# A change to a kernel

A Trainium2 kernel in raw Bass. Each change is traced through the code before it is run; then its result is given, and at the end why.

## The inputs

From the reference program:

~~~python
D_MODEL = 1024
BATCH = 1
SEQ = 256
DEPTH = 2
CTX_LEN = 256
GRID_W = 64
MLA_HEADS = 8
MLA_NOPE = 64
MLA_ROPE = 32
MLA_V = 64
MLA_QK = MLA_NOPE + MLA_ROPE
Q_LORA = 768
KV_LORA = 256
NA_HEADS = 8
NA_DIM = 64
NA_KH = 8
NA_KW = 16
D_FF = 4 * D_MODEL
N_BRANCH = 2
ROPE_BASE = 10000.0
ROPE_PAIRS = MLA_ROPE // 4
EPS = 1e-6
Q_BLOCK = 128
OFF_CQ = N_BRANCH * D_MODEL
OFF_CKV = OFF_CQ + Q_LORA
OFF_KR = OFF_CKV + KV_LORA
OFF_NA = OFF_KR + MLA_ROPE
IN_COLS = OFF_NA + 3 * NA_HEADS * NA_DIM
N_MEM = 256
GROUP_WIDTH = 512
D_MIX = 4 * GROUP_WIDTH
NORM_EPS = 1e-6
RET_HEADS = 4
RET_HEAD_DIM = 128
RET_CHUNK = 128
SSD_HEADS = 8
SSD_HEAD_DIM = 64
SSD_GROUPS = 2
SSD_STATE = 128
SSD_CONV = 4
SSD_CHUNK = 128
SSD_BC = SSD_GROUPS * SSD_STATE
SSD_CONV_DIM = GROUP_WIDTH + 2 * SSD_BC
SSD_NORM_GROUP = GROUP_WIDTH // SSD_GROUPS
DT_MIN = 1e-3
DT_MAX = 1e-1
A_INIT_MIN = 1.0
A_INIT_MAX = 16.0
SB_HEADS = 4
SB_HEAD_DIM = 128
SB_BLOCK = 128
MEM_HEADS = 4
MEM_HEAD_DIM = 128
def setup_inputs(seed=0):
    out = dict(first_inputs(seed))
    for name, value in second_inputs(seed + 1).items():
        if name != "x":
            out[name + "_2"] = value
    return out
def setup_inputs(seed=0):
    import zlib
    import numpy as np
    out = dict(_drawn_inputs(seed))
    spreads = {}
    factors = {'g_qa': 8.0,
     'g_mla_q': 8.0,
     'g_mla_k': 8.0,
     'g_na_q': 8.0,
     'g_na_k': 8.0,
     'rpb': 8.0,
     'pre_norm_g_2': 2.781,
     'post_norm_g_2': 4.782,
     'conv_b_2': 4.294,
     'd_skip_2': 200.0,
     'ssd_norm_g_2': 18.338,
     'mem_norm_g_2': 8.0}
    for name, (base, spread) in spreads.items():
        noise = np.random.default_rng([zlib.crc32(name.encode()), seed]).standard_normal(out[name].shape)
        drawn = base * np.exp(spread * noise) if base else spread * noise
        out[name] = jnp.asarray(drawn.astype(out[name].dtype))
    for name, factor in factors.items():
        out[name] = (out[name] * factor).astype(out[name].dtype)
    return out
~~~

## The kernel

This version passes the check below. Parts that the changes do not touch are left out, as marked.

~~~python
from contextlib import ExitStack
import numpy as np
import concourse.bass as bass
from concourse import mybir
F32 = mybir.dt.float32
ALU = mybir.AluOpType
ACT = mybir.ActivationFunctionType
AXX = mybir.AxisListType.X
P = 128
D, L, T, TC = 1024, 2, 256, 256
KT = D // P
TT = T + TC
QL, KVL, NH, NOPE, ROPE, VD = 768, 256, 8, 64, 32, 64
# ... lines 14 to 22 left out
AHEAD = 3
VALUES_AT = (1, 4, 5)
QUAD = (0, 2, 1, 3)
LINE = 128
HALF = 8
# ... lines 28 to 31 left out
FILL_FROM, FILL_STEPS = (34, 18), (4, 2)
# ... lines 33 to 39 left out
GROUP = 3
# ... lines 41 to 52 left out
(O_RQ, O_RK, O_RV, O_RG, O_XBC, O_Z, O_DT, O_SQ, O_SK, O_SV, O_SG, O_MQ, O_MG, _) = np.cumsum(
    [0, 512, 512, 512, 512, 1024, 512, 8, 512, 512, 512, 512, 512, 512]).tolist()
def weight_entries():
    out = []
    late = [2 * FIRST]
    def add(key, src, l, k0, nk, cols):
        out.append((key, src, l, k0, nk, cols))
        if l == 0 and src != "w_ada":
            for _ in range(AFTER.get((key[0], *key[2:]), 0)):
# ... lines 62 to 162 left out
def ring_slots(chunks):
    out, small, held, big, pairs = [], {}, [], {}, {}
    for i, (entries, _) in enumerate(chunks):
# ... lines 166 to 191 left out
def columns(sizes):
    at, out = 0, {}
    for name, n in sizes:
        out[name] = (at, at + n)
        at += n
    return out, at
PARAMS, NPARAMS = columns([
# ... lines 199 to 201 left out
CONST, NCONST = columns([("ident", P), ("ones", P), ("pair", P), ("rot", P), ("half", 2), ("eps", 1), ("one", 1),
# ... lines 203 to 205 left out
def program(nc, dram, numbers):
    chunks, place = weight_chunks()
    ctx = ExitStack()
    with ctx:
        def sb(name, shape):
            return ctx.enter_context(nc.sbuf_tensor(name, shape, F32))
        sems, count, seen, rings, turn, freed = {}, {}, {}, {}, {}, {}
        def sem(name):
            if name not in sems:
                sems[name] = ctx.enter_context(nc.semaphore(name))
# ... lines 216 to 223 left out
        def event(name, *key):
            assert not numbers or (name, *key) in numbers, (name, *key)
            return sem(name), numbers.get((name, *key), 1)
        def buffers(ring_name, items):
            rings[ring_name], freed[ring_name] = items, [None] * len(items)
        def take(eng, ring_name, key, until, among=None):
            places = among or range(len(rings[ring_name]))
            s = places[turn.get((ring_name, among), 0) % len(places)]
            turn[ring_name, among] = turn.get((ring_name, among), 0) + 1
# ... lines 233 to 236 left out
            return rings[ring_name][s]
        def chunk_used(i, *a):
            return numbers.get(("chunk_used", i, *a), ("none",))
        def given(ring_name, key):
            return rings[ring_name][numbers.get(("slot", ring_name, key), 0)]
        def bank(key):
            return given("bank", key)
        buffers("bank", [ctx.enter_context(nc.psum_tensor(f"bank{i}", [P, 512], F32)) for i in range(BANKS)])
# ... lines 245 to 261 left out
        par = sb("par", [P, NPARAMS])
# ... lines 263 to 282 left out
        def part(name, shape, at):
            return nc.alloc_sbuf_tensor_at(name, shape, F32R, offset=at)
# ... lines 285 to 308 left out
        def splits_until(at, key, ahead, later):
# ... lines 310 to 316 left out
            return [(h // 2, h % 2) for h in range(at, end) if slots[h // 2][0] == 1 or (slots[h // 2][0] == 3 and h % 2 == 0)], end
# ... lines 318 to 327 left out
        def p(name, l=None):
            a, b = PARAMS[name]
            n = (b - a) // L if l is not None else b - a
            return par[:, a + (l or 0) * n:a + (l or 0) * n + n]
# ... lines 332 to 335 left out
        ident, ones, pair, eps, one = c("ident"), c("ones"), c("pair"), c("eps"), c("one")
# ... lines 337 to 358 left out
        at = 2048 + 2 * HALF
        conv_in = wide[:, at:at + 8 * T].rearrange("p (i t) -> p i t", i=8)
        at += 8 * T
        xbc = wide[:, at:at + 2048].rearrange("p (i t) -> p i t", i=8)
        at += 2048
        heads2, vals2 = {}, {}
        turned_at = at
        for name in ("rq", "rk", "sq", "sk", "mq", "memk"):
            heads2[name] = wide[:, at:at + 1024].rearrange("p (h t) -> p h t", h=4)
            at += 1024
        for name in ("rv", "sv", "memv", "xs"):
            vals2[name] = wide[:, at:at + 1024].rearrange("p (t e) -> p t e", t=2)
            at += 1024
        assert at <= 16384 + 2 * HALF
# ... lines 373 to 431 left out
        block = ctx.enter_context(nc.Block())
        @block.tensor
        def _(pe):
            used = {"chunk": -1, "open": set()}
            def next_bank(*key, until, among=None):
                return take(pe, "bank", key, until, among)
            def weights(*key):
                i, off, nk, w = place[key]
                if (i,) != used["chunk"]:
                    used["chunk"] = (i,)
                    pe.wait_ge(*event(loaded(i), i))
                used["open"].add((i,))
                slot = (small if slots[i][0] > 1 else ring)[:, slots[i][1], :]
                return slot[:, off:off + nk * w].rearrange("p (k w) -> p k w", k=nk)
            def split_weights(key):
                i, off, nk, w = place[key]
                piece = (i, half_of(key)) if slots[i][0] == 1 else (i,)
                if piece != used["chunk"]:
                    used["chunk"] = piece
                    pe.wait_ge(*event("w_lo", *piece))
                used["open"].add(piece)
                if slots[i][0] == 3:
                    both = small_hi[:, slots[i][3], :], small_lo[:, slots[i][1], :]
                else:
                    both = [w_parts[slots[i][3]][:, a, :] for a in range(2)]
                return [v[:, off:off + nk * w].rearrange("p (k w) -> p k w", k=nk) for v in both]
            def split_product(ps, w, k, hi, lo, nk):
                pe.matmul(ps, w[0][:, k, :], hi, start=k == 0, stop=False)
                pe.matmul(ps, w[0][:, k, :], lo, start=False, stop=False)
                return pe.matmul(ps, w[1][:, k, :], hi, start=False, stop=k == nk - 1)
            def split_linear(ps, key, hi, lo, ready):
                w = split_weights(key)
                nk = place[key][2]
                for k in range(nk):
                    if ready:
                        pe.wait_ge(*event(*ready, k))
                    mm = split_product(ps, w, k, hi[:, k, :], lo[:, k, :], nk)
                return mm
            def full(ins, *key, more=False):
                ins.then_inc(*signal("psum_full", *key))
                for piece in used["open"]:
                    seen[("chunk_used", *piece)] = ("psum_full", *key)
                if not more:
                    used["open"] = set()
            def half_full(ins, *key):
                i = place[key][0]
                ins.then_inc(*signal("half_used", *key))
                seen[("chunk_used", i)] = ("half_used", *key)
                used["open"].discard((i,))
            def linear(out, w, src, ready=None, first=True, last=True):
                nk = w.shape[1]
                for k in range(nk):
                    if ready:
# ... lines 485 to 492 stand in the diff
                    if k == n - 1 or n <= 2:
                        pe.wait_ge(*event("squared", name, l, k))
# ... lines 495 to 500 stand in the diff
                pe.matmul(ps[:, 0:T], ones, given("sq", (name, l, KT - 2))[:, cut[a]], start=True, stop=False)
                pe.wait_ge(*event("squared", name, l, KT - 1, a))
                mm = pe.matmul(ps[:, 0:T], ones, given("sq", (name, l, KT - 1))[:, cut[a]], start=False, stop=True)
                mm.then_inc(*signal("psum_full", "ss", name, l, a))
            def half_tile(done, n, a, hi, lo, *key):
                ps = next_bank(*key, n, a, until=(done, *key[1:], n, a))
                full(split_linear(ps[:, 0:T], (*key, n), hi[:, :, cut[a]], lo[:, :, cut[a]], None), *key, n, a,
                     more=(a, n) != (1, KT - 1))
            def closing_tiles(done, norm, nl, hi, lo, *key):
                half_tile(done, KT - 2, 0, hi, lo, *key)
                half_tile(done, KT - 1, 0, hi, lo, *key)
                half_tile(done, KT - 2, 1, hi, lo, *key)
                half_sum(norm, nl, 0)
                half_tile(done, KT - 1, 1, hi, lo, *key)
            def head_sum(name, i, l, w, among=None):
                if name in ("nq", "nk"):
                    return sum_squares((name, i), l, 1, w, pair)
                ps = next_bank("ss", (name, i), l, until=("rs_log", (name, i), l), among=among)
                s = given("sq", ((name, i), l, 0))
                pe.wait_ge(*event("squared", (name, i), l, 0))
                mm = pe.matmul(ps[0:QK, 0:w], ones[0:QK, 0:QK], s[0:QK, 0:w], start=True, stop=True)
                full(mm, "ss", (name, i), l)
            def rotate(key, rows, src, until, among=None):
                ps = next_bank(*key, until=until, among=among)
                mm = pe.matmul(ps[rows, 0:T], c("rot")[rows, rows], src, start=True, stop=True)
                full(mm, *key)
            def nv_tile(l, i, t):
                ps = next_bank("nv", l, i, t, until=("v_copied", "nv", l, i, t))
                for a in range(2):
                    w = split_weights(("nv", l, i, a))
                    for k in range(4):
                        hi, lo = (v[:, 4 * a + k, P * t:P * t + P] for v in (h_hi1, h_lo1))
                        pe.matmul(ps[:, 0:256], hi, w[0][:, k, :], start=4 * a + k == 0, stop=False)
                        pe.matmul(ps[:, 0:256], hi, w[1][:, k, :], start=False, stop=False)
                        mm = pe.matmul(ps[:, 0:256], lo, w[0][:, k, :], start=False, stop=4 * a + k == KT - 1)
                full(mm, "nv", l, i, t)
            def split_values(name, l, lw, i):
                banks = [next_bank(name, l, i, t, until=("v_copied", name, l, i, t)) for t in range(2)]
                for a in range(2):
                    w = split_weights((name, lw, i, a))
                    for t in range(2):
                        for k in range(4):
                            hi, lo = (v[:, 4 * a + k, P * t:P * t + P] for v in (h2_hi, h2_lo))
                            pe.matmul(banks[t][:, 0:256], hi, w[0][:, k, :], start=4 * a + k == 0, stop=False)
                            pe.matmul(banks[t][:, 0:256], hi, w[1][:, k, :], start=False, stop=False)
                            mm = pe.matmul(banks[t][:, 0:256], lo, w[0][:, k, :], start=False, stop=4 * a + k == KT - 1)
                        if a:
                            full(mm, name, l, i, t, more=t == 0)
                    if a == 0:
                        half_full(mm, name, lw, i, 0)
            def softmax_attention(tiles, per, between=None, beyond=None, fill=None):
                open_pair = []
                turn_banks = TURN_BANKS if per == 4 else LATE_BANKS[lw]
                def values_behind(j):
# ... lines 555 to 561 left out
                    if u % 4 == 3:
                        ps = next_bank(tiles[j][0], "Y", u // 4, until=("y_copied", tiles[j][0], u // 4), among=VALUE_BANKS)
                        value_pair(tiles[j], j // 4, ps, 0)
                        open_pair.append((tiles[j], j // 4, ps))
                for i in range(len(tiles) + AHEAD):
                    if i < len(tiles):
                        rows_apart = tiles[i][0][0][0] == "n"
                        for g, u, nk, score, _ in tiles[i:i + 1 + rows_apart] if not (rows_apart and i % 2) else []:
                            ps = next_bank(g, "S", u, until=("exp", g, u), among=turn_banks)
# ... lines 571 to 575 left out
                    if i >= AHEAD:
                        g, u, nk, _, _ = tiles[i - AHEAD]
                        pe.wait_ge(*event("probs", g, u))
                        ps = next_bank(g, "T", u, until=("probT", g, u), among=turn_banks)
                        for k in range(nk):
                            mm = pe.transpose(ps[:, P * k:P * k + P], given("prob", (g, u))[:, P * k:P * k + P], ident)
                        full(mm, g, "T", u)
                    if i > AHEAD:
                        values_behind(i - AHEAD - 1)
                    if fill:
                        fill(i)
                values_behind(len(tiles) - 1)
                if open_pair:
                    value_pair(*open_pair.pop(), 1)
            def one_value(tile):
                g, u, _, _, value = tile
                pe.wait_ge(*event("probT", g, u))
                ps = next_bank(g, "Y", u // 2, until=("mem_gated", g, u // 2), among=LATE_BANKS[lw])
                full(value(ps, u // 2), g, "Y", u // 2)
            def value_pair(tile, unit, ps, half):
                g, u, nk, _, value = tile
                if half == 0:
                    pe.wait_ge(*event("probT", g, u))
                mm = value(ps, u // 4, probT_pair[unit % 2], range(nk // 2 * half, nk // 2 * half + nk // 2))
                if half:
                    full(mm, g, "Y", u // 4)
            def modulation(l, j):
                pe.wait_ge(*event(f"ada_in{j}", j))
                ps = next_bank("ada", l, j, until=("ada_copied", l, j))
                for k in range(KT):
                    mm = pe.matmul(ps[0:2, 0:256], silc[:, 2, 2 * k:2 * k + 2], ada[:, j, k, :],
                                   start=k == 0, stop=k == KT - 1)
                mm.then_inc(*signal("psum_full", "ada", l, j))
            def turn_modulation(l, j):
                ps = next_bank("adaT", l, j, until=("mod", l, j))
                row = given("tmp", ("ada", l, j))
                pe.wait_ge(*event("ada_copied", l, j))
                for i in range(2):
                    mm = pe.transpose(ps[:, 2 * i:2 * i + 2], row[0:2, P * i:P * i + P], ident[0:2, 0:2])
                mm.then_inc(*signal("psum_full", "adaT", l, j))
            def first_norm():
                for n in range(4):
                    ps = next_bank("c_row", n, until=("c_row", n))
                    pe.wait_ge(*event("c_diag", n))
                    full(pe.matmul(ps[:, :], ones, c_diag[:, 512 * n:512 * n + 512], start=True, stop=True), "c_row", n)
                modulation(0, 4)
                modulation(0, 5)
                turn_modulation(0, 4)
                ps = next_bank("ss", "n1", 0, until=("rs_log", "n1", 0))
                for k in range(4):
                    pe.wait_ge(*event("squared", "n1", 0, k))
                    mm = pe.matmul(ps[:, 0:TT], ones, given("sq", ("n1", 0, k))[:, 0:TT], start=k == 0, stop=False)
                    mm.then_inc(*signal("square_summed", "n1", 0, k))
                turn_modulation(0, 5)
                pe.wait_ge(*event("square_used", "n1", 0, 5))
                pe.matmul(ps[:, 0:TT], ones, given("sq", ("n1", 0, 6))[:, 0:TT], start=False, stop=False)
                pe.wait_ge(*event("squared", "n1", 0, 7))
                full(pe.matmul(ps[:, 0:TT], ones, given("sq", ("n1", 0, 7))[:, 0:TT], start=False, stop=True), "ss", "n1", 0)
# ... lines 634 to 639 stand in the diff
                cw = TT - t0
                if l == 0:
                    pe.wait_ge(*event("silu_c"))
                    first_norm()
                banks = [next_bank("cq", l, i, until=(copied_by("cq", l), "cq", l, i)) for i in range(GROUP)]
                group_w = [split_weights(("cq", l, i)) for i in range(GROUP)]
                for k in range(KT):
                    if l and k == 6:
                        half_sum("n1", l, 1)
                    pe.wait_ge(*event("h_lo", "n1", l, k))
                    last = [split_product(banks[i][:, 0:cw], group_w[i], k, h_hi1[:, k, t0:TT], h_lo1[:, k, t0:TT], KT)
                            for i in range(GROUP)]
                    if l == 0 and k == 0:
                        turn_modulation(0, 1)
                    if l == 0 and k == 1:
                        modulation(0, 2)
                    if l == 0 and k == 2:
                        turn_modulation(0, 2)
                for i in range(GROUP):
                    full(last[i], "cq", l, i, more=i < GROUP - 1)
                def project(name, i, c0):
                    ps = next_bank(name, l, i, until=(copied_by(name, l), name, l, i))
                    full(split_linear(ps[:, 0:TT - c0], (name, l, i), h_hi1[:, :, c0:TT], h_lo1[:, :, c0:TT], None),
                         name, l, i)
                def project_heads(name, c0, behind=None):
                    for i in range(5):
                        if i < 4:
                            project(name, i, c0)
                        if i == 0 and behind:
                            behind()
                        if i and not (behind and i == 4):
                            head_sum(name, i - 1, l, TT - c0)
                def project_keys(behind=None):
                    for k in range(KT):
                        pe.wait_ge(*event("h_lo", "n1", l, len(streams(l)) - KT + k))
                    project("ckv", 0, 0)
                    if behind:
                        behind()
                    project("ckv", 1, 0)
                    ps = next_bank("kr", l, 0, until=("copied", "kr", l, 0))
                    full(split_linear(ps[0:QK, :], ("kr", l), h_hi1, h_lo1, None), "kr", l, 0)
                for i in range(GROUP, 6):
                    project("cq", i, t0)
                if l == 0:
                    project_keys()
                    sum_squares("cq", l, 6, cw)
                    sum_squares("ckv", l, 2, TT)
                    project_heads("nq", t0)
                else:
                    project_heads("nq", t0, lambda: sum_squares("cq", l, 6, cw))
                    project_keys(lambda: head_sum("nq", 3, l, cw))
                    sum_squares("ckv", l, 2, TT)
                project_heads("nk", 0)
# ... lines 693 to 703 left out
                def latent_values(t):
                    w = weights("uv", l)
                    ps = next_bank("mv", l, 0, t, until=("v_copied", "mv", l, 0, t), among=VALUE_BANKS if t == 3 else LATENT_BANKS)
# ... lines 707 to 712 left out
                def query_sum(i):
                    ps = next_bank("ss", ("mq", i), l, until=("rs_log", ("mq", i), l), among=QUERY_BANKS)
                    pe.wait_ge(*event("q_added", l, i))
                    mm = pe.matmul(ps[:, 0:cw], pair, given("sq", (("mq", i), l, 0))[:, 0:cw], start=True, stop=True)
                    full(mm, "ss", ("mq", i), l)
                for i in range(6):
                    g, part_of = divmod(i, 3)
                    by = ("q_added", l, 2 * g + 1) if part_of == 0 else ("roped", "mq", l, 4 * g + 2 * part_of - 1)
                    ps = next_bank("mq", l, i, until=by, among=QUERY_TILES[i])
                    w = split_weights(("uq", l, i))
                    for k in range(6):
                        if i == 0:
                            pe.wait_ge(*event("cq_lo", l, k))
                        mm = split_product(ps[:, 0:cw], w, k, cq_hi[k][:, t0:TT], cq_lo[:, k, t0:TT], 6)
# ... lines 727 to 741 left out
                        hd, qt = head_tile(gname, u)
                        a, r = rows(hd)
                        q = qcol + P * qt
                        if gname[:3] == "mla":
                            pe.wait_ge(*event("roped", "mq", l, u // 2))
                            pe.wait_ge(*event("k_ready", l, u // 2))
                        else:
                            pe.wait_ge(*event("normed", ("nk", 3), l, 0))
                        return pe.matmul(ps[:, 0:P * nk], qs[r, a, q:q + P], ks[r, a, 0:P * nk], start=True, stop=True)
                    def value(ps, pair, turned, ks):
                        for i, t in [(0, t) for t in range(4)] + ([(1, t) for t in range(4)] if gname[0] == "n" else []):
                            pe.wait_ge(*event("v_copied", "mv" if gname[0] == "m" else "nv", l, i, t))
                        for k in ks:
                            for a in range(2):
                                v = VD * (2 * pair + a)
                                mm = pe.matmul(ps[VD * a:VD * a + VD, 0:T], vs[:, k, v:v + VD],
                                               turned[:, a, k, :], start=k == 0, stop=k == nk - 1)
                        return mm
                    return [((gname, l), u, nk, score, value) for u in range(2 * NH)]
                h_hi, h_lo = h_hi2[l][:, :, t0:TT], h_parts[:, 1, :, t0:TT]
                gate_hi = h_hi1[:, :, t0:TT]
                b_hi, b_lo = b_high[l][:, :, t0:TT], b_parts[:, 1, :, t0:TT]
                def turn_tile(name, n, hi, lo, by, ready=None):
                    ps = next_bank(name, l, n, until=(by, name, l, n))
                    full(split_linear(ps[:, 0:cw], (name, l, n), hi, lo, ready if n == 0 else None), name, l, n)
                gate_bank = [None]
                def gate_step(i):
                    n, step = divmod(i - FILL_FROM[l], FILL_STEPS[l])
                    if not 0 <= n < KT:
                        return
                    if step == 0:
                        gate_bank[0] = next_bank("g1", l, n, until=("gate_exp", "g1", l, n), among=GATE_BANKS)
                    w = split_weights(("g1", l, n))
                    at = KT // FILL_STEPS[l]
                    for k in range(at * step, at * step + at):
                        if n == 0:
                            pe.wait_ge(*event("h_lo", "h", l, k))
                        mm = split_product(gate_bank[0][:, 0:cw], w, k, gate_hi[:, k, :], h_lo[:, k, :], KT)
                    if step == FILL_STEPS[l] - 1:
                        full(mm, "g1", l, n)
                softmax_attention([t for g in groups(l) for t in head_tiles(*g[0:7])], 4, between=last_values, fill=gate_step)
                for n in range(KT):
                    turn_tile("g2", n, gate_hi, h_lo, "gate_exp")
                    turn_tile("mo", n, b_hi, b_lo, "merged", ("b_lo", "y", l))
                    turn_tile("no", n, b_hi[:, 4:8, :], b_lo[:, 4:8, :], "merged", ("b_lo", "y4", l))
                banks = [next_bank("out", l, n, until=("x_attn", l, n)) for n in range(2)]
                weight = [split_weights(("out", l, n)) for n in range(2)]
                for k in range(KT):
                    pe.wait_ge(*event("b_lo", "yg", l, k))
                    last = [split_product(banks[n][:, 0:cw], weight[n], k, yg_hi[l][:, k, t0:TT], yg_lo[:, k, t0:TT], KT)
                            for n in range(2)]
                full(last[0], "out", l, 0, more=True)
                full(last[1], "out", l, 1)
                for n in range(2, KT if l else KT - 2):
# ... lines 796 to 802 stand in the diff
                    if g == 0:
                        banks = [next_bank("ff1", l, n, until=("relu", l, n)) for n in range(2)]
                        weight = [split_weights(("ff1", l, n)) for n in range(2)]
                        if l:
                            for k in range(KT):
                                pe.wait_ge(*event("h_lo", "n2", l, k))
                                last = [split_product(banks[n][:, 0:cw], weight[n], k, h_hi[:, k, :], h_lo[:, k, :], KT)
                                        for n in range(2)]
                        else:
                            for a in range(2):
                                for k in range(KT):
                                    if (a, k) == (0, 6):
                                        half_sum("n2", l, 1)
                                    pe.wait_ge(*event("h_lo", "n2", l, k, a))
                                    last = [split_product(banks[n][:, cut[a]], weight[n], k, h_hi[:, k, cut[a]], h_lo[:, k, cut[a]], KT)
                                            for n in range(2)]
                        full(last[0], "ff1", l, 0, more=True)
                        full(last[1], "ff1", l, 1)
                    for n in range(GT * g + (0 if g else 2), GT * g + GT):
                        ps = next_bank("ff1", l, n, until=("relu", l, n))
                        full(split_linear(ps[:, 0:cw], ("ff1", l, n), h_hi, h_lo, None), "ff1", l, n)
                        if (l, n) == (1, GT + 1):
                            sum_squares("mem", 2, KT, T)
                    closing = (l, g) == (0, NG - 1)
                    for n in range(KT - 2 if closing else KT):
                        ps = next_bank("ff2", l, g, n, until=("x_mlp", l, g, n))
                        full(split_linear(ps[:, 0:cw], ("ff2", l, g, n), b_hi, b_lo,
                                          ("b_lo", "ff", l, g) if n == 0 else None), "ff2", l, g, n)
                    if closing:
                        closing_tiles("x_mlp", "n1", 1, b_hi, b_lo, "ff2", l, g)
            def memory_keys(l, i, where="memn_h"):
                ps = next_bank("memk", l, i, until=("copied2", "memk", l, i))
                full(linear(ps[:, 0:T], weights("memk", l - L, i), lambda k: memn[where][:, k, :], (where, l)), "memk", l, i)
            def memory_values(l, i, t, among=None):
                ps = next_bank("memv", l, i, t, until=("v_copied", "memv", l, i, t), among=among)
                for a in range(2):
                    w = weights("memv", l - L, i, a)
                    for k in range(4):
                        mm = pe.matmul(ps[:, 0:256], memn["memn_h"][:, 4 * a + k, P * t:P * t + P], w[:, k, :],
                                       start=4 * a + k == 0, stop=4 * a + k == KT - 1)
                full(mm, "memv", l, i, t)
            memory_keys(L, 0, "memn")
            sum_squares("n3", L, KT, T)
            memory_keys(L, 1, "memn")
            memory_keys(L, 2, "memn")
            pe.wait_ge(*event("con2_in"))
            for lw in range(L):
                l = L + lw
                def causal_scores(key, by, ks, qs, among=None):
                    ps = next_bank(*key, until=by, among=among)
                    pe.matmul(ps[:, 0:T], ks[:, 0:P], qs, start=True, stop=True)
                    full(pe.matmul(ps[:, T:W2], ks[:, P:T], qs[:, P:T], start=True, stop=True), *key)
                def causal_product(ps, v, g, rows=slice(0, P)):
                    pe.matmul(ps[rows, 0:T], v[:, 0, :], g[:, 0:T], start=True, stop=False)
                    return pe.matmul(ps[rows, P:T], v[:, 1, :], g[:, T:W2], start=False, stop=True)
                freed_by = {"xbc": "copied", "rq": "roped", "rk": "roped", "sq": "copied2", "sk": "copied2", "mq": "copied2"}
                banks = [next_bank(name, l, i, until=(freed_by[name], name, l, i)) for name, i in PROJ2[0:2]]
                pair_w = [split_weights((name, lw, i)) for name, i in PROJ2[0:2]]
                for k in range(KT):
                    pe.wait_ge(*event("h2_lo", l, k))
                    last = [split_product(banks[a][:, 0:T], pair_w[a], k, h2_hi[:, k, :], h2_lo[:, k, :], KT) for a in range(2)]
# ... lines 864 to 880 left out
                def gate_tile(n):
                    i = GATES[n]
                    ps = next_bank("gate", l, i, until=("gated_in", "gate", l, i), among=GATE_BANKS if n > 11 else None)
# ... lines 884 to 919 left out
                for hd in range(4):
# ... lines 921 to 923 left out
                    if hd == 0:
                        for g in range(2):
                            sum_squares(("ssd", g), l, 2, T)
# ... lines 927 to 935 left out
                def sb_tail(v):
                    pe.wait_ge(*event("sb_softplus", l, v))
                    ps = next_bank("sbT", l, v, until=("sb_tail", l, v), among=LATE_BANKS[lw])
                    s = given("sq", ("sb", l, v))
                    pe.matmul(ps[:, 0:T], c2("ge"), s[:, 0:T], start=True, stop=False)
                    pe.matmul(ps[:, P:T], ones, s[:, T:W2], start=False, stop=True)
                    full(pe.matmul(ps[:, T:W2], c2("ge"), s[:, T:W2], start=True, stop=True), "sbT", l, v)
                def sb_value(hd):
# ... lines 944 to 946 left out
                    ps = next_bank("sbY", l, hd, until=("gated", l, 8 + hd), among=LATE_BANKS[lw])
                    mm = causal_product(ps, vals2["sv"][:, :, P * hd:P * hd + P], given("work", ("sb_logit", l, hd)))
                    full(mm, "sbY", l, hd)
                def ret_mean(hd):
                    pe.wait_ge(*event("ret_y", l, hd))
                    ps = next_bank("retM", l, hd, until=("ret_centre", l, hd), among=LATE_BANKS[lw])
                    full(pe.matmul(ps[:, 0:T], ones, y2(hd), start=True, stop=True), "retM", l, hd)
                def turn_x(j):
# ... lines 955 to 957 left out
                    ps = next_bank("x_turn", j, until=("x_turned", j), among=LATE_BANKS[lw])
# ... lines 959 to 970 left out
                for hd in range(4):
                    sum_squares(("ret", hd), l, 1, T, among=LATE_BANKS[lw])
# ... lines 973 to 1017 left out
                def output_rows(banks, c, a):
                    w = split_weights(("out2", lw, c, a))
                    for t in range(2):
                        for i in range(2):
# ... lines 1022 to 1025 left out
                            pe.matmul(banks[t][:, :], hi, w[0][:, i, :], start=k == 0, stop=False)
                            pe.matmul(banks[t][:, :], hi, w[1][:, i, :], start=False, stop=False)
                            mm = pe.matmul(banks[t][:, :], lo, w[0][:, i, :], start=False, stop=k == 15)
# ... lines 1029 to 1032 left out
                def row_banks(c):
                    return [next_bank("out2", l, c, t, until=("row_scaled", c, t), among=QUERY_BANKS if c else GATE_BANKS)
                            for t in range(2)]
                def first_half():
                    if lw + 1 < L:
                        output_half(next_bank("out2", l, 0, until=("out_copied", l, 0), among=GATE_BANKS), 0, 0)
# ... lines 1039 to 1041 left out
                if lw + 1 == L:
                    for j in range(1, 16):
                        if j in (1, 8):
                            banks = row_banks(1) if j == 8 else [bank(("out2", l, 0, t)) for t in range(2)]
                        output_rows(banks, j // 8, j % 8)
                    break
                for n in range(KT):
                    ps = bank(("out2", l, 0)) if n == 0 else next_bank("out2", l, n, until=("out_copied", l, n), among=OUT_BANKS)
# ... lines 1050 to 1054 left out
                sum_squares("n4", l, KT, T)
                if lw + 1 < L:
# ... lines 1057 to 1059 left out
                    sum_squares("n3", l + 1, KT, T)
                    memory_values(l + 1, 0, 1)
        @block.sync
        def _(sp):
            sp.dma_start(par[:, :], dram["par"]).then_inc(*signal("par_in", by=16))
# ... lines 1065 to 1074 left out
            at = [0]
            def weight_chunk(i):
                size = chunks[i][1]
                kd, slot, old, _, _ = slots[i]
# ... lines 1079 to 1084 left out
                sp.dma_start(to[:, slot, 0:size], dram["w"][at[0]:at[0] + P * size].rearrange("(p s) -> p s", p=P)).then_inc(*signal(loaded(i), i, by=16))
                at[0] += P * size
# ... lines 1087 to 1107 left out
        def _(pool):
# ... lines 1109 to 1131 left out
        def _(act):
# ... lines 1133 to 1138 left out
            def square(name, l, k, n, src, rows=slice(0, P), kr=False):
                until = ("square_used", name, l, k) if k < n - 2 else ("psum_full", "ss", name, l)
                if (name, l, k) in (("n2", 0, KT - 3), ("n1", 1, KT - 3)):
# ... lines 1142 to 1157 left out
            def closing_norm(name, l, done, used, high):
# ... lines 1159 to 1166 left out
                if name == "n2":
# ... lines 1168 to 1180 left out
            def softmax(tiles, per, between=None, spare=None):
                for i in range(len(tiles) + AHEAD):
                    if i >= AHEAD:
# ... lines 1184 to 1186 left out
                        if behind >= 0:
                            last, u, _ = tiles[behind]
# ... lines 1189 to 1207 left out
            split_next = {"at": 0}
            l_now = [0]
            def split_half(i, a):
                _, slot, _, pair, before = slots[i]
                cols = slice(SLOT // 2 * a, SLOT // 2 * a + SLOT // 2)
                split_next["at"] = 2 * i + a + 1
# ... lines 1214 to 1220 left out
            def split_weights(key, ahead=2, later=0):
                pieces, end = splits_until(split_next["at"], key, ahead, later)
                for i, a in pieces:
# ... lines 1224 to 1226 left out
                    _, slot, _, pair, before = slots[i]
# ... lines 1228 to 1233 left out
                split_next["at"] = max(split_next["at"], end)
            act.preload_act_table_set("natural_log_exp_and_others")
            act.wait_ge(*event("par_in"))
            act.activation(silc[:, 0, :], p("c"), ACT.Exp, scale=-1.0).then_inc(*signal("c_exp"))
            act.wait_ge(*event("con_in"))
            for l in range(L):
                l_now[0] = l
                t0 = q0(l)
                cw = TT - t0
                def high_n2(k, a):
                    act.wait_ge(*event("scaled", "n2", l, k, a))
                    if k == 0:
                        act.wait_ge(*event("psum_full", "out", l, KT - 1, a))
                    act.activation(h_hi2[l][:, k, cut[a]], given("raw", ("n2", l, k, a))[:, cut[a]], ACT.Identity,
                                   bias=mod(l, a)[:, 24 + k:25 + k]).then_inc(*signal("h_hi", "n2", l, k, a))
                def norm2():
                    rms("n2", l, D, P, cw, ("scaled", "n2", l, KT - 1))
                    for k in range(KT):
                        act.wait_ge(*event("scaled", "n2", l, k))
                        if k == 0:
                            act.wait_ge(*event("psum_full", "out", l, KT - 1))
                        r = given("raw", ("n2", l, k))
# ... lines 1256 to 1259 left out
                        ins.then_inc(*signal("h_hi", "n2", l, k))
# ... lines 1261 to 1281 left out
                def high_h(j):
                    k, _, both = streams(l)[j]
# ... lines 1284 to 1341 left out
                if l == 0:
                    projected_keys()
                    rms("cq", l, QL, P, cw, ("normed", "cq", l, 5))
                    rms("ckv", l, KVL, P, TT, ("normed", "ckv", l, 1))
                    projected_heads("nq", t0)
                else:
                    projected_heads("nq", t0, lambda: rms("cq", l, QL, P, cw, ("normed", "cq", l, 5)))
# ... lines 1349 to 1372 left out
                def query_rms(i):
                    rms(("mq", i), l, QK, P, cw, ("roped", "mq", l, 2 * i + 1))
                for i in range(6):
# ... lines 1376 to 1381 left out
                    ps = bank(("mq", l, i))[:, 0:cw]
                    for a in range(2 if part_of == 0 else 0):
                        v = take(act, "sq", ("rope", 2 * g + a, l), ("q_added", l, 2 * g + a))
                        act.activation(v[:, 0:cw], ps, ACT.Square, scale=c("half")[:, a:a + 1]).then_inc(*signal("rope_squared", l, 2 * g + a))
# ... lines 1386 to 1394 left out
                def split_gate(g, u):
# ... lines 1396 to 1401 left out
                    n, at = divmod(tile_index(l, g, u) - FILL_FROM[l], FILL_STEPS[l])
                    if at == 0 and n > 0:
                        gate_exp1(n - 1)
                def gate_exp1(n):
                    act.wait_ge(*event("psum_full", "g1", l, n))
                    act.activation(gate1(n)[:, t0:TT], bank(("g1", l, n))[:, 0:cw], ACT.Exp, scale=-1.0).then_inc(*signal("gate_exp", "g1", l, n))
# ... lines 1408 to 1417 left out
                for n in range(KT):
# ... lines 1419 to 1423 left out
                    act.activation(e[:, 0:cw], bank(("g2", l, n))[:, 0:cw], ACT.Exp, scale=-1.0).then_inc(*signal("gate_exp", "g2", l, n))
                    logistic(gate1(n)[:, t0:TT], "gate_one", "gate_sig", "g1", l, n)
                    logistic(e[:, 0:cw], "gate_one", "gate_sig", "g2", l, n)
# ... lines 1427 to 1431 left out
                for n in range(KT if l else KT - 2):
# ... lines 1433 to 1435 left out
                    square("n2", l, n, KT, x[:, n, t0:TT])
# ... lines 1437 to 1440 left out
                else:
                    split_weights(("out", l, KT - 1), later=None)
                    closing_norm("n2", l, ("x_attn", l), ("scaled", "n2", l, KT - 1, 1), lambda k: high_n2(k, 0))
# ... lines 1444 to 1662 left out
        def _(dve):
# ... lines 1664 to 1714 left out
            split_next = {"at": 0}
            def split_half(i, a):
                _, slot, _, pair, _ = slots[i]
                cols = slice(SLOT // 2 * a, SLOT // 2 * a + SLOT // 2)
                split_next["at"] = 2 * i + a + 1
# ... lines 1720 to 1722 left out
            def split_weights(key, ahead=2, later=0):
                pieces, end = splits_until(split_next["at"], key, ahead, later)
                for i, a in pieces:
# ... lines 1726 to 1728 left out
                    _, slot, _, pair, _ = slots[i]
# ... lines 1730 to 1733 left out
                split_next["at"] = max(split_next["at"], end)
# ... lines 1735 to 1738 left out
            dve.wait_ge(*event("par_in"))
# ... lines 1740 to 1816 left out
            for l in range(L):
                t0 = q0(l)
                cw = TT - t0
                def scale_h(j):
                    k, _, both = streams(l)[j]
# ... lines 1822 to 1831 left out
                def low_h(j):
                    k, _, both = streams(l)[j]
# ... lines 1834 to 1871 left out
                def closing_norm(base, done, norm, nl, scale, low, ahead, *key):
# ... lines 1873 to 1882 left out
                    early = 2 if norm == "n2" else 0
# ... lines 1884 to 1894 left out
                def gains(which, g, l):
                    for s in range(2):
                        at = 8 + 24 * which
                        then(dve.scalar_tensor_tensor(amp[:, which, :, s], mod(l, s)[:, at:at + 8], 1.0, p(g, l),
# ... lines 1899 to 1927 left out
                def row_blocks(n):
                    for _ in range(n if l == 0 else 0):
# ... lines 1930 to 1974 left out
                for i in range(6):
# ... lines 1976 to 1980 left out
                    if i > 1:
                        add_square("cq", l, i - 1, cw)
# ... lines 1983 to 2025 left out
                def add_rope(i):
                    v = given("sq", (("mq", i), l, 0))[:, 0:cw]
                    dve.wait_ge(*event("rope_squared", l, i))
                    dve.wait_ge(*event("squared", ("mq", i), l, 0))
                    dve.tensor_tensor(v, v, given("sq", ("rope", i, l))[:, 0:cw], ALU.add).then_inc(*signal("q_added", l, i))
                def scale_query(h):
                    i, g = h // 2, h // 4
                    r = slice(NOPE * (h % 2), NOPE * (h % 2) + NOPE)
                    at = ROPE * QUAD.index(h % 4)
                    rs = given("rs", (("mq", i), l))
                    dve.wait_ge(*event("rs", ("mq", i), l))
                    dve.scalar_tensor_tensor(mq[0:NOPE, h, t0:TT], bank(("mq", l, 3 * g + 1 + i % 2))[r, 0:cw], gq[r, l:l + 1],
                                             rs[r, 0:cw], ALU.mult, ALU.mult)
                    if h % 2 == 0:
                        dve.wait_ge(*event("q_roped", l, g))
                    dve.tensor_tensor(mq[NOPE:QK, h, t0:TT], quad(g)[at:at + ROPE, t0:TT], rs[at:at + ROPE, 0:cw],
                                      ALU.mult).then_inc(*signal("roped", "mq", l, h))
                def gain_quad(g):
                    dve.wait_ge(*event("psum_full", "mq", l, 3 * g))
                    dve.tensor_scalar(quad(g)[:, t0:TT], bank(("mq", l, 3 * g))[:, 0:cw], gq[:, 4 + l:5 + l], None,
# ... lines 2046 to 2104 left out
                def merge(name, other, n):
                    e = gate1(n)[:, t0:TT] if name == "g1" else given("tmp", (name, l, n))[:, 0:cw]
                    dve.wait_ge(*event("psum_full", other, l, n))
                    dve.wait_ge(*event("gate_sig", name, l, n))
                    dve.tensor_tensor(e, e, bank((other, l, n))[:, 0:cw], ALU.mult).then_inc(*signal("merged", other, l, n))
# ... lines 2110 to 2112 left out
                for n in range(KT):
# ... lines 2114 to 2117 left out
                    one_plus(given("tmp", ("g2", l, n))[:, 0:cw], "gate_exp", "gate_one", "g2", l, n)
# ... lines 2119 to 2137 left out
                for n in range(KT if l else KT - 2):
# ... lines 2139 to 2141 left out
                    if n > 1:
                        add_square("n2", l, n - 1, cw)
# ... lines 2144 to 2150 left out
                def scale_n2(k, a):
                    r = take(dve, "raw", ("n2", l, k, a), ("h_lo", "n2", l, k, a))
                    dve.scalar_tensor_tensor(r[:, cut[a]], x[:, k, cut[a]], amp[:, 1, k, a:a + 1], given("rs", ("n2", l))[:, cut[a]],
                                             ALU.mult, ALU.mult).then_inc(*signal("scaled", "n2", l, k, a))
                def low_n2(k, a):
                    dve.wait_ge(*event("h_hi", "n2", l, k, a))
                    dve.scalar_tensor_tensor(h_parts[:, 1, k, cut[a]], given("raw", ("n2", l, k, a))[:, cut[a]],
                                             mod(l, a)[:, 24 + k:25 + k], h_hi2[l][:, k, cut[a]].bitcast(F32), ALU.add,
                                             ALU.subtract).then_inc(*signal("h_lo", "n2", l, k, a))
                if l == 0:
                    split_weights(("out", l, KT - 1), later=None)
                    closing_norm(16, "x_attn", "n2", l, lambda k: scale_n2(k, 0), lambda k: low_n2(k, 0), lambda i: None, "out", l)
                    split_weights(("ff1", l, 0), ahead=1, later=1)
                    dve.wait_ge(*event("rs", "n2", l, 1))
# ... lines 2165 to 2169 left out
                else:
                    dve.wait_ge(*event("rs", "n2", l))
                for k in range(KT + 1 if l else 0):
                    if k < KT:
                        r = take(dve, "raw", ("n2", l, k), ("h_lo", "n2", l, k))
                        for s in ((1, 0) if t0 == 0 else (0,)):
                            cols = slice((1 - s) * TC, (1 - s) * TC + TC)
                            ins = dve.scalar_tensor_tensor(
                                r[:, cols], x[:, k, cols], amp[:, 1, k, s:s + 1],
                                given("rs", ("n2", l))[:, cols.start - t0:cols.stop - t0], ALU.mult, ALU.mult)
                        ins.then_inc(*signal("scaled", "n2", l, k))
                    if k:
                        v = k - 1
                        r = given("raw", ("n2", l, v))
                        dve.wait_ge(*event("h_hi", "n2", l, v))
# ... lines 2185 to 2188 left out
                        ins.then_inc(*signal("h_lo", "n2", l, v))
                split_weights(("ff1", l, 0))
                for g in range(NG):
                    for n in range(GT * g, GT * g + GT + 1):
                        if n < GT * g + GT:
                            r = take(dve, "raw", ("ff", l, n), ("b_lo", "ff", l, g, n % GT))[:, t0:TT]
                            dve.wait_ge(*event("psum_full", "ff1", l, n))
                            dve.tensor_scalar(r, bank(("ff1", l, n))[:, 0:cw], 0.0, None, ALU.max).then_inc(*signal("relu", l, n))
# ... lines 2197 to 2242 left out
            for lw in range(L):
# ... lines 2244 to 2305 left out
                def ssd_du(hd):
# ... lines 2307 to 2310 left out
                    dve.tensor_scalar(du[:, b, P:2 * P], ones, delta[:, 4, 8 + hd:9 + hd], None, ALU.mult)
# ... lines 2312 to 2485 left out
def lay_out(a):
# ... lines 2487 to 2495 left out
    chunks, _ = weight_chunks()
# ... lines 2497 to 2516 left out
    par = np.zeros((P, NPARAMS), np.float32)
    for name, v in params.items():
        par[:, PARAMS[name][0]:PARAMS[name][1]] = v
# ... lines 2520 to 2545 left out
    return {"w": w, "post": post, "par": par, "rows": rows, "rows0": rows0, "ada": ada, "bias": bias, "mem": feature_major(a["mem_2"][0]),
            "x": feature_major(np.concatenate([a["ctx"][0], a["x"][0]])), **fixed}
def constants():
# ... lines 2549 to 2552 left out
    put(con, CONST, "ones", 1.0)
# ... lines 2554 to 2586 left out
def kernel(**inputs):
# ... lines 2588 to 2595 left out
    _, numbers = build({})
# ... lines 2597 to 2601 left out
~~~

## The check

Each version is built for the chip and then run in the instruction-level simulator with its race detector on. The run must end, and the outputs must be finite and agree with the reference within bounds. A version can fail by a data race, a semaphore race, a deadlock, NaN or inf, wrong values, a read of memory that it has not written, or a refusal by the build. The simulator fills memory that was never written with NaN and refuses most reads of bytes that still belong to an earlier tile. The race detector takes semaphore waits and drains, with what follows from them, as order. Queue order serves between TensorE's matmuls and transposes, except in the row-tile case below; on another engine it does not order a compute instruction's write after an earlier compute instruction's read, whatever the distance. It also counts as data races, when nothing orders them, two engines on one PSUM bank and 32-partition quadrant, reads included; two matmuls from different row tiles of one tiling mode into one bank and quadrant; and two Pool instructions in which different Q7 cores both read or both write the same 16 partitions, the cores being counted from each operand's start partition. A wait on an engine's compute instruction covers its earlier compute instructions. Most reads of SBUF or PSUM bytes last written under another tensor's name are refused, padding included.

## Change 1, to the kernel above

~~~diff
--- before.py
+++ after.py
@@ -485,8 +485,9 @@
                         pe.wait_ge(*event(*ready, k))
                     mm = pe.matmul(out, w[:, k, :], src(k), start=first and k == 0, stop=last and k == nk - 1)
                 return mm
-            def sum_squares(name, l, n, w, stationary=ones, among=None):
+            def sum_squares(name, l, n, w, stationary=ones, among=None, idle=(0, 0)):
                 ps = next_bank("ss", name, l, until=("rs_log", name, l), among=among)
+                idle_products(ps, w, idle[0])
                 if n > 2:
                     pe.wait_ge(*event("square_used", name, l, n - 3))
                 for k in range(max(0, n - 2), n):
@@ -495,6 +496,10 @@
                     mm = pe.matmul(ps[:, 0:w], stationary, given("sq", (name, l, k))[:, 0:w],
                                    start=k == max(0, n - 2), stop=k == n - 1)
                 full(mm, "ss", name, l)
+                idle_products(ps, w, idle[1])
+            def idle_products(ps, at, n):
+                for _ in range(n):
+                    pe.matmul(ps[:, at:at + 192], par[:, 0:P], par[:, 0:192], start=True, stop=True)
             def half_sum(name, l, a):
                 ps = next_bank("ss", name, l, a, until=("rs_log", name, l, a))
                 pe.wait_ge(*event("square_used", name, l, KT - 3, a))
@@ -634,6 +639,8 @@
                 modulation(0, 0)
                 turn_modulation(0, 0)
                 modulation(0, 1)
+            pe.wait_ge(*event("par_in"))
+            idle_products(rings["bank"][7], 0, 5)
             pe.wait_ge(*event("con_in"))
             for l in range(L):
                 t0 = q0(l)
@@ -796,7 +803,7 @@
                     ps = next_bank("out", l, n, until=("x_attn", l, n))
                     full(split_linear(ps[:, 0:cw], ("out", l, n), yg_hi[l][:, :, t0:TT], yg_lo[:, :, t0:TT], None), "out", l, n)
                 if l:
-                    sum_squares("n2", l, KT, cw)
+                    sum_squares("n2", l, KT, cw, idle=(3, 7))
                 else:
                     closing_tiles("x_attn", "n2", l, yg_hi[l], yg_lo, "out", l)
                 for g in range(NG):
~~~

### Trace

1. The hunks in order.
- `sum_squares` gains `idle=(0, 0)` and calls `idle_products(ps, w, idle[0])` right after taking its PSUM bank.
- After `full(mm, "ss", name, l)` it calls `idle_products(ps, w, idle[1])`. The new helper issues `n` matmuls into `ps[:, at:at + 192]` from `par[:, 0:P]` and `par[:, 0:192]`, with `start=True, stop=True`, no wait and no increment.
- At the start of the TensorE stream: a wait on `par_in`, then five idle matmuls into `rings["bank"][7]`, columns 0 to 191.
- The `n2` sum for `l` = 1 passes `idle=(3, 7)`. All other callers keep (0, 0) and emit nothing new.

2. Are the operands legal and written? `par` is an F32 SBUF tensor `[P, NPARAMS]`, filled whole by `sp.dma_start(par[:, :], dram["par"])` with `signal("par_in", by=16)`. The stationary operand is 128×128 and the moving one 128×192, both from partition 0. The output is 192 fp32 columns, 768 bytes, inside one 2 KiB bank. The column list of `PARAMS` is left out, so `NPARAMS` ≥ 192 cannot be confirmed from the printed lines. The new `pe.wait_ge(*event("par_in"))` puts the DMA before every read of `par` on TensorE.

3. The opening five products on bank 7. The value of `BANKS` is left out; index 7 needs all eight banks. At that point in the TensorE stream no `next_bank` has run, since `modulation` and `first_norm` are called from the `l` loop after `con_in`. No other engine has a `psum_full` to read yet. The first real user of bank 7 is a later matmul on the same queue with `start=True`, and its reader waits on that matmul's signal, which covers the earlier idle ones. These five are ordered.

4. Where do the `n2` idle products land? The lines for the `n2` norm give `cw = TT - t0`, with columns `cols.start - t0` and only `s = 0` when `t0` ≠ 0, that is columns 256 to 511. The definition of `q0` is left out, but layer 1 uses whole-width `sum_squares` while layer 0 splits into `cut[a]` halves of `T`, which fits `cw` = 256 for `l` = 1. The sum then occupies `ps[:, 0:256]` and the idle products `ps[:, 256:448]`. The columns are disjoint but lie in the same `[P, 512]` bank, on all 128 partitions. With `cw` = 512 the slice would leave the tensor, which the design of `at = w` does not intend.

5. The three products before the sum. `next_bank("ss", "n2", 1, until=("rs_log", "n2", 1))` goes through `take`, whose waiting lines are left out; its purpose with `freed` is to wait for the previous holder's `until` event. The three matmuls follow it on TensorE. Then come `k` = 6 with `start=True` and `k` = 7 with `stop=True`. The `start` at `k` = 6 clears the bank's written-bits and overwrites columns 0 to 255, and `k` = 7 adds. No idle matmul sits inside this group, so the sum is intact.

6. Do the seven products after the sum spoil the value? Each has `start=True`. The Trainium skill's page "PSUM — Partial Sum Buffer" says such a matmul clears only the bits over the bank, and unwritten bytes keep their data. The group has already closed at `k` = 7, so columns 0 to 255 keep the sum.

7. Are those seven ordered against the reader of the bank? `full(mm, "ss", name, l)` attaches `psum_full, ss, n2, 1` to the `k` = 7 matmul, before the idle ones. ScalarE's `norm2` calls `rms("n2", l, D, P, cw, ...)`. Its body is left out, but the bank's `until=("rs_log", name, l)` names the read that releases it, and that read must follow the `psum_full` signal. The wait covers TensorE instructions up to `k` = 7 and no later ones. The seven idle matmuls carry no increment and wait on nothing, `rs_log` included. So TensorE writes columns 256 to 447 while the reader takes columns 0 to 255 of the same bank, all four quadrants, with no semaphore between them in either direction. The same skill page states that two engines on one bank and quadrant collide even at disjoint columns, and the check counts that pairing as a data race.

8. Does anything later close the gap? After the idle products TensorE goes to `ff1` and waits on `h_lo, n2, 1, k`, which depends on the norm's read. That wait comes after the seven matmuls in the stream, so it orders later instructions only. The reader's event numbers come from `signal` calls, and the change adds none, so no semaphore count moves and no deadlock or semaphore race arises.

9. Weighing. Steps 2, 3, 5 and 6 close, subject to the omitted sizes of `PARAMS` and `BANKS`. The one fault found is structural and holds on every schedule: seven TensorE writes into the `ss, n2, 1` bank after its `psum_full`, unordered with the `rs_log` read of that bank. The expected first failure is a PSUM bank conflict reported as a data race in layer 1.

Verdict before the run: it fails with a data race (chance of passing: 7 in 100).

### Result

The version failed with a data race.

~~~text
PsumBankConflict: PSUM bank conflict (core 0): Activation READ(bank7) and the earlier PE WRITE(bank7) both use PSUM bank 7, partitions 0-31, and nothing orders them: the earlier instruction is PE instruction #5379 and engine Activation is only synchronized with PE instructions through #5372.
Prior Instruction I-6976 :  PE Matmult out=[dt.float32@bank7_set+256:[[512, 128], [1, 192]]] in=[dt.float32@par_set:[[250, 128], [1, 192]], dt.float32@par_set:[[250, 128], [1, 128]]] start_tensor_calc=True stop_tensor_calc=True tile_size=(128, 128) tile_position=(0, 0) 
Current Instruction I-16017 : ACT Activation wait:S[psum_full]>=512 out=[dt.float32@rs_set+1024:[[1536, 128], [1, 256]]] in=[dt.float32@bank7_set:[[512, 128], [1, 256]], dt.float32@con_set+514:[[1028, 128], [1, 1]], 0.0009765625, 0] func=ActivationFunctionType.Ln  update:S[rs_log]++1
~~~

## Trying a fix

Step 7 found it: PE #5379 is the seventh idle matmul past #5372, likely the `psum_full` matmul, writing `bank7` from column 256 while Activation's `Ln` reads columns 0 to 255. These seven need a TensorE-held bank with no reader yet: `ff1`'s `banks[0]`.

~~~diff
--- before.py
+++ after.py
@@ -486,7 +486,7 @@
                     mm = pe.matmul(out, w[:, k, :], src(k), start=first and k == 0, stop=last and k == nk - 1)
                 return mm
-            def sum_squares(name, l, n, w, stationary=ones, among=None, idle=(0, 0)):
+            def sum_squares(name, l, n, w, stationary=ones, among=None, idle=0):
                 ps = next_bank("ss", name, l, until=("rs_log", name, l), among=among)
-                idle_products(ps, w, idle[0])
+                idle_products(ps, w, idle)
                 if n > 2:
                     pe.wait_ge(*event("square_used", name, l, n - 3))
@@ -497,5 +497,4 @@
                                    start=k == max(0, n - 2), stop=k == n - 1)
                 full(mm, "ss", name, l)
-                idle_products(ps, w, idle[1])
             def idle_products(ps, at, n):
                 for _ in range(n):
@@ -804,5 +803,5 @@
                     full(split_linear(ps[:, 0:cw], ("out", l, n), yg_hi[l][:, :, t0:TT], yg_lo[:, :, t0:TT], None), "out", l, n)
                 if l:
-                    sum_squares("n2", l, KT, cw, idle=(3, 7))
+                    sum_squares("n2", l, KT, cw, idle=3)
                 else:
                     closing_tiles("x_attn", "n2", l, yg_hi[l], yg_lo, "out", l)
@@ -810,4 +809,5 @@
                     if g == 0:
                         banks = [next_bank("ff1", l, n, until=("relu", l, n)) for n in range(2)]
+                        idle_products(banks[0], 0, 7 if l else 0)
                         weight = [split_weights(("ff1", l, n)) for n in range(2)]
                         if l:
~~~

The seven products now follow the `next_bank` wait for `ff1` tile 0 and precede its `psum_full`, for which the `relu` reader waits. The real group's `start` at `k` = 0 overwrites columns 0 to 191, so no value changes. No semaphore count or allocation changes. The three products before the sum and the opening five keep their places. The remaining risk is a fault in code after the layer-1 norm, which the first run may not have reached. Chance of passing: 93 in 100.

The patched version passed the check.

The pass bears out the cause and cures the fault: the seven products now write a bank whose `relu` reader waits for a later `psum_full`. The patched version was not run on a chip. All fifteen idle products in layer 1 and at the opening stay. The seven now also wait for the `next_bank` calls of both `ff1` tiles. That those calls wait for the last reader of each bank rests on the omitted lines of `take`; the pass agrees with it. The remaining `idle` caller, with three products before its sum, needs no mending.

## Why change 1 failed

The check and the Trainium skill's page "PSUM — Partial Sum Buffer" give the rule: two engines on one bank and quadrant collide even at disjoint columns. Before the change, the matmul carrying `psum_full` was TensorE's last write to the sum's bank before the read.

A chip could fail too: the signal releases the read without waiting for the seven, and that page reports an error status and, in most cases, wrong data for a colliding reader (not run on a chip).

The trace in hindsight. The forecast of the trace was right, and step 7 decided it. Step 4 inferred `cw` = 256 with `q0` left out; the message confirms a write from column 256, 192 wide, and a read 256 wide. Step 7 rested on the omitted `rms` body; the reader is ScalarE's `Ln`, updating `rs_log`. The doubts of steps 2 and 3 close: `par` has rows of 250, at least 192, and `bank7` exists. Step 3, and step 5 with the omitted waits of `take`, concern products that the patched version keeps, and it passed with them.

To carry over. When matmuls are added that write a PSUM bank which another engine reads, check whether they are issued after the matmul that carries the bank's ready signal. If so, that signal does not order them before the bank's reader. Unless another wait orders the two, they race, and disjoint columns do not protect the same bank and quadrant.
